# Reordering the MoE expert passes: light experts moved to passes 1, 2 and the last, with a new rank-to-pass map in the routing code

A Trainium2 kernel in raw Bass, reviewed for correctness before it was run.

## The reference

~~~python
import math
import jax, jax.numpy as jnp
from jax import lax
import numpy as np
D_MODEL = 1024
BATCH = 1
SEQ = 256
DEPTH = 2
CHUNK = 64
N_META = 16
Q_BLOCK = 128
EPS = 1e-6
ROPE_THETA = 10000.0
RET_HEADS = 4
RET_QK_DIM = 128
RET_V_DIM = 128
RET_QK_W = RET_HEADS * RET_QK_DIM
RET_WIDTH = RET_HEADS * RET_V_DIM
MLA_HEADS = 4
MLA_NOPE = 128
MLA_ROPE = 64
MLA_V = 128
MLA_Q_RANK = 256
MLA_KV_RANK = 128
MLA_WIDTH = MLA_HEADS * MLA_V
MIX_WIDTH = RET_WIDTH + MLA_WIDTH
IN_SIZES = (RET_QK_W, RET_QK_W, RET_WIDTH, RET_WIDTH, MLA_Q_RANK, MLA_KV_RANK, MLA_ROPE)
D_IN = sum(IN_SIZES)
IN_SPLITS = tuple(int(s) for s in np.cumsum(IN_SIZES)[:-1])
D_FF = 3584
N_EXPERTS = 8
TOP_K = 2
N_DENSE = (DEPTH + 1) // 2
N_MOE = DEPTH // 2
kernel_name = "hybrid_retention_mla_moe_chunk_causal"
def rms_norm(x, g):
    xf = x.astype(jnp.float32)
    y = xf * lax.rsqrt(jnp.mean(xf * xf, axis=-1, keepdims=True) + EPS)
    return (y * g.astype(jnp.float32)).astype(x.dtype)
def head_rms(t):
    tf = t.astype(jnp.float32)
    return (tf * lax.rsqrt(jnp.mean(tf * tf, axis=-1, keepdims=True) + EPS)).astype(t.dtype)
def to_heads(t, h):
    b, l, _ = t.shape
    return t.reshape(b, l, h, -1).transpose(0, 2, 1, 3)
def from_heads(t):
    b, h, l, d = t.shape
    return t.transpose(0, 2, 1, 3).reshape(b, l, h * d)
def rope(t, pos):
    d = t.shape[-1]
    inv = ROPE_THETA ** (-jnp.arange(0, d, 2, dtype=jnp.float32) / d)
    ang = pos[:, None] * inv[None, :]
    cos, sin = jnp.cos(ang), jnp.sin(ang)
    tf = t.astype(jnp.float32)
    t1, t2 = tf[..., : d // 2], tf[..., d // 2:]
    out = jnp.concatenate([t1 * cos - t2 * sin, t1 * sin + t2 * cos], axis=-1)
    return out.astype(t.dtype)
def chunk_end(p):
    if p < N_META:
        return N_META
    return N_META + ((p - N_META) // CHUNK + 1) * CHUNK
def retention(q, k, v):
    b, h, l, dk = q.shape
    dv = v.shape[-1]
    dt = q.dtype
    pad = (-N_META) % CHUNK
    padw = ((0, 0), (0, 0), (pad, 0), (0, 0))
    q, k, v = jnp.pad(q, padw), jnp.pad(k, padw), jnp.pad(v, padw)
    lp = l + pad
    nc = lp // CHUNK
    qc = q.reshape(b, h, nc, CHUNK, dk)
    kc = k.reshape(b, h, nc, CHUNK, dk)
    vc = v.reshape(b, h, nc, CHUNK, dv)
    log_gamma = jnp.log1p(-jnp.exp2(-5.0 - jnp.arange(h, dtype=jnp.float32)))
    idx = jnp.arange(CHUNK, dtype=jnp.float32)
    dist = jnp.abs(idx[:, None] - idx[None, :])
    decay_in = jnp.exp(log_gamma[:, None, None] * dist).astype(dt)
    xi = jnp.exp(log_gamma[:, None] * (idx + 1.0)).astype(dt)
    zeta = jnp.exp(log_gamma[:, None] * (CHUNK - 1.0 - idx)).astype(dt)
    g_chunk = jnp.exp(log_gamma * CHUNK).astype(dt)
    scores = jnp.einsum('bhncd,bhnsd->bhncs', qc, kc) * decay_in[None, :, None]
    y_intra = jnp.einsum('bhncs,bhnse->bhnce', scores, vc)
    kv_chunk = jnp.einsum('bhnsd,bhnse->bhnde', kc * zeta[None, :, None, :, None], vc)
    def step(state, kv):
        return g_chunk[None, :, None, None] * state + kv, state
    s0 = jnp.zeros((b, h, dk, dv), dt)
    _, s_prev = lax.scan(step, s0, jnp.moveaxis(kv_chunk, 2, 0))
    y_inter = jnp.einsum('bhncd,nbhde->bhnce', qc, s_prev) * xi[None, :, None, :, None]
    y = (y_intra + y_inter).reshape(b, h, lp, dv)
    return y[:, :, pad:]
def latent_attention(c_q, c_kv, k_rope, q_norm, w_uq, kv_norm, w_ukv, pos, chunk_ids):
    l = c_q.shape[1]
    q = to_heads(rms_norm(c_q, q_norm) @ w_uq, MLA_HEADS)
    q_nope, q_pe = q[..., :MLA_NOPE], rope(q[..., MLA_NOPE:], pos)
    kv = to_heads(rms_norm(c_kv, kv_norm) @ w_ukv, MLA_HEADS)
    k_nope, v = kv[..., :MLA_NOPE], kv[..., MLA_NOPE:]
    k_pe = rope(k_rope, pos)
    scale = (MLA_NOPE + MLA_ROPE) ** -0.5
    outs = []
    for q0 in range(0, l, Q_BLOCK):
        q1 = min(q0 + Q_BLOCK, l)
        kend = min(chunk_end(q1 - 1), l)
        s = (jnp.einsum('bhqd,bhkd->bhqk', q_nope[:, :, q0:q1], k_nope[:, :, :kend])
             + jnp.einsum('bhqd,bkd->bhqk', q_pe[:, :, q0:q1], k_pe[:, :kend])) * scale
        mask = chunk_ids[q0:q1, None] >= chunk_ids[None, :kend]
        s = jnp.where(mask, s.astype(jnp.float32), -jnp.inf)
        p = jax.nn.softmax(s, axis=-1).astype(v.dtype)
        outs.append(jnp.einsum('bhqk,bhkd->bhqd', p, v[:, :, :kend]))
    return jnp.concatenate(outs, axis=2)
def swiglu(h, w_gate, w_up, w_down):
    return (jax.nn.silu(h @ w_gate) * (h @ w_up)) @ w_down
def moe_swiglu(h, router_w, w_gate, w_up, w_down):
    logits = (h @ router_w).astype(jnp.float32)
    top_val, top_idx = lax.top_k(logits, TOP_K)
    gates = jax.nn.softmax(top_val, axis=-1)
    gate_dense = jnp.sum(jax.nn.one_hot(top_idx, N_EXPERTS, dtype=jnp.float32) * gates[..., None], axis=-2)
    gate_dense = gate_dense.astype(h.dtype)
    out = jnp.zeros_like(h)
    for e in range(N_EXPERTS):
        out = out + gate_dense[..., e:e + 1] * swiglu(h, w_gate[e], w_up[e], w_down[e])
    return out
def setup_inputs(seed: int = 0) -> dict:
    key = jax.random.key(seed)
    ks = jax.random.split(key, 24)
    f32 = jnp.float32
    def nrm(k, shape, fan_in):
        return jax.random.normal(k, shape, f32) * (fan_in ** -0.5)
    def gain(k, shape):
        return 1.0 + 0.02 * jax.random.normal(k, shape, f32)
    return {
        "x": jax.random.normal(ks[0], (BATCH, SEQ, D_MODEL), f32),
        "meta_tokens": jax.random.normal(ks[1], (N_META, D_MODEL), f32),
        "attn_norm": gain(ks[2], (DEPTH, D_MODEL)),
        "w_in": nrm(ks[3], (DEPTH, D_MODEL, D_IN), D_MODEL),
        "q_norm": gain(ks[4], (DEPTH, MLA_Q_RANK)),
        "w_uq": nrm(ks[5], (DEPTH, MLA_Q_RANK, MLA_HEADS * (MLA_NOPE + MLA_ROPE)), MLA_Q_RANK),
        "kv_norm": gain(ks[6], (DEPTH, MLA_KV_RANK)),
        "w_ukv": nrm(ks[7], (DEPTH, MLA_KV_RANK, MLA_HEADS * (MLA_NOPE + MLA_V)), MLA_KV_RANK),
        "ret_out_gain": gain(ks[8], (DEPTH, RET_WIDTH)),
        "mla_out_gain": gain(ks[9], (DEPTH, MLA_WIDTH)),
        "w_out": nrm(ks[10], (DEPTH, MIX_WIDTH, D_MODEL), MIX_WIDTH),
        "ffn_norm": gain(ks[11], (DEPTH, D_MODEL)),
        "dense_w_gate": nrm(ks[12], (N_DENSE, D_MODEL, D_FF), D_MODEL),
        "dense_w_up": nrm(ks[13], (N_DENSE, D_MODEL, D_FF), D_MODEL),
        "dense_w_down": nrm(ks[14], (N_DENSE, D_FF, D_MODEL), D_FF),
        "router_w": nrm(ks[15], (N_MOE, D_MODEL, N_EXPERTS), D_MODEL),
        "moe_w_gate": nrm(ks[16], (N_MOE, N_EXPERTS, D_MODEL, D_FF), D_MODEL),
        "moe_w_up": nrm(ks[17], (N_MOE, N_EXPERTS, D_MODEL, D_FF), D_MODEL),
        "moe_w_down": nrm(ks[18], (N_MOE, N_EXPERTS, D_FF, D_MODEL), D_FF),
        "final_norm": gain(ks[19], (D_MODEL,)),
    }
def reference(x, meta_tokens, attn_norm, w_in, q_norm, w_uq, kv_norm, w_ukv,
              ret_out_gain, mla_out_gain, w_out, ffn_norm, dense_w_gate, dense_w_up,
              dense_w_down, router_w, moe_w_gate, moe_w_up, moe_w_down, final_norm):
    b = x.shape[0]
    meta = jnp.broadcast_to(meta_tokens.astype(x.dtype)[None], (b, N_META, x.shape[-1]))
    h_res = jnp.concatenate([meta, x], axis=1)
    l = h_res.shape[1]
    p_int = jnp.arange(l, dtype=jnp.int32)
    pos = p_int.astype(jnp.float32)
    chunk_ids = jnp.where(p_int < N_META, 0, 1 + (p_int - N_META) // CHUNK)
    for layer in range(DEPTH):
        hn = rms_norm(h_res, attn_norm[layer])
        proj = hn @ w_in[layer]
        r_q, r_k, r_v, r_g, c_q, c_kv, k_rope = jnp.split(proj, IN_SPLITS, axis=-1)
        rq = rope(to_heads(r_q, RET_HEADS), pos) * (RET_QK_DIM ** -0.5)
        rk = rope(to_heads(r_k, RET_HEADS), pos)
        rv = to_heads(r_v, RET_HEADS)
        y_ret = from_heads(head_rms(retention(rq, rk, rv)))
        y_ret = y_ret * ret_out_gain[layer] * jax.nn.silu(r_g)
        y_mla = latent_attention(c_q, c_kv, k_rope, q_norm[layer], w_uq[layer],
                                 kv_norm[layer], w_ukv[layer], pos, chunk_ids)
        y_mla = from_heads(head_rms(y_mla)) * mla_out_gain[layer]
        mixed = jnp.concatenate([y_ret, y_mla], axis=-1) @ w_out[layer]
        h_res = h_res + mixed
        hn = rms_norm(h_res, ffn_norm[layer])
        li = layer // 2
        if layer % 2 == 0:
            ff = swiglu(hn, dense_w_gate[li], dense_w_up[li], dense_w_down[li])
        else:
            ff = moe_swiglu(hn, router_w[li], moe_w_gate[li], moe_w_up[li], moe_w_down[li])
        h_res = h_res + ff
    out = rms_norm(h_res, final_norm)
    return out[:, N_META:]
_drawn_inputs = setup_inputs
def setup_inputs(seed=0):
    import zlib
    import numpy as np
    out = dict(_drawn_inputs(seed))
    spreads = {}
    factors = {'ret_out_gain': 4.641, 'final_norm': 8.163, 'q_norm': 3.572, 'ffn_norm': 3.396}
    for name, (base, spread) in spreads.items():
        noise = np.random.default_rng([zlib.crc32(name.encode()), seed]).standard_normal(out[name].shape)
        drawn = base * np.exp(spread * noise) if base else spread * noise
        out[name] = __import__('jax').numpy.asarray(drawn.astype(out[name].dtype))
    for name, factor in factors.items():
        out[name] = (out[name] * factor).astype(out[name].dtype)
    return out
~~~

## The kernel before

This version passed the check below.

Parts that the change does not touch are left out, as marked.

~~~python
from contextlib import ExitStack
import numpy as np
import concourse.bass as bass
from concourse import mybir
F32 = mybir.dt.float32
F32R = mybir.dt.float32r
I32 = mybir.dt.int32
ALU = mybir.AluOpType
ACT = mybir.ActivationFunctionType
AX = mybir.AxisListType
P = 128
D = 1024
DK = D // P
META = 16
FRAMES = 256
L = META + FRAMES
CHUNK = 64
EPS = 1e-6
HEADS = 4
QR, KVR = 256, 128
ROPE = 64
SCALE = (P + ROPE) ** -0.5
DFF = 3584
EXPERTS = 8
CAP = 96
TOK = 32
TILES_OF = CAP // TOK
SMALL = CAP - TOK
LIGHT = range(TILES_OF - SMALL // TOK, TILES_OF)
LIGHTS = 3
LIGHT_AT = [EXPERTS - 1 - 2 * r for r in range(LIGHTS)]
BIG = 1e30
SCRATCH = 13632
GAIN_AT = 10144
UNIT = 2048
SLOTS = 6
HSLOTS = 3
MOE_SLOTS = SLOTS + 2 * HSLOTS + 4
UQ_COLS, UKV_COLS = 1536, 1024
DECAY, MASK = 384, 416
T1_COLS, T2_COLS = HEADS * DECAY + MASK, L
ATTN_UNITS = 18
CHUNKS = DFF // 256
FFN_UNITS = 3 * CHUNKS
DENSE_AT = ATTN_UNITS
ATTN1_AT = ATTN_UNITS + FFN_UNITS
MOE_AT = 2 * ATTN_UNITS + FFN_UNITS
FF_GROUPS = 4
FQ = DFF // (4 * FF_GROUPS)
FF_TILES = 4 * FQ // P
EXPERT_UNITS = FF_GROUPS * (DK + (FF_TILES + 1) // 2)
N_UNITS = MOE_AT + EXPERTS * EXPERT_UNITS
ROUNDS = -(-FRAMES // CAP)
PASSES = ROUNDS * EXPERTS
SLOT_COLS = PASSES + 1
UP_BANKS = [(0, 1, 2), (3, 4, 0), (1, 2, 3), (4, 0, 1)]
DOWN_BANKS = (5, 6, 7)
U_UQ, U_UKV, U_RV, U_RG, U_T1, U_RG2, U_T2, U_WO = 6, 7, 8, 10, 11, 12, 13, 14
G_ATTN, G_FFN, G_RET, G_MLA, G_Q, G_KV, G_COLS = 0, 16, 32, 40, 48, 52, 54
C_COS, C_SIN, C_COS64, C_SIN64 = 0, L, 2 * L, 3 * L
C_ID = 4 * L
C_TRI, C_IOTA = C_ID + P, C_ID + 2 * P
C_LOW = C_IOTA + P
C_ROW = C_LOW + EXPERTS * EXPERTS
C_QUARTER = C_ROW + HEADS * P
C_COLS = C_QUARTER + 1
TILES = [(META, P), (META + P, P), (0, META)]
OUTS = (["ckv", "kpe", "cq0", "cq1", "q0", "q1", "sckv", "scq", "q2", "q3", "k0", "k1", "k2", "k3",
         "qpe0", "qpe1", "qn0", "qn1", "qn2", "qn3", "kn0", "kn1", "kn2", "kn3", "v0", "v1", "v2",
         "rT0", "rT1", "rT2", "rT3", "rv0", "rv1", "rv2", "g0", "yM0", "g1", "yM1", "g2", "yM2", "yM3", "yR0", "sM", "yR1", "yR2", "bM0", "bM1", "bM2", "bM3",
         "yR3", "g3", "sR", "bR0", "bR1", "bR2", "bR3"])
N_OUTS = len(OUTS)
PROB_TILES = [(P, 0, META + P), (P, META + P, MASK), (META, MASK, MASK + META)]
SCORE_BANKS = [6, 7, 4, 5]
GROUPS = [(0, 4), (4, 6), (6, 7), (7, 8)]
ROPES = ["kpe", "q0", "q1", "q2", "q3", "k0", "k1", "k2", "k3", "qpe0", "qpe1"]
N_ROPES = len(ROPES)
DIRECT = (U_UQ, U_UKV, U_T1, U_T2)
def ffn_order():
    order = [("g", 0), ("u", 0)]
    for c in range(1, CHUNKS):
        order += [("g", c), ("u", c), ("d", c - 1)]
    return order + [("d", CHUNKS - 1)]
def moe_order():
    def up(g):
        return [("w", g, k) for k in range(DK)]
    def down(g):
        return [("d", g, i) for i in range((FF_TILES + 1) // 2)]
    return up(0) + up(1) + up(2) + up(3) + down(0) + down(1) + down(2) + down(3)
FFN_ORDER = ffn_order()
FFN_POS = {key: n for n, key in enumerate(FFN_ORDER)}
MOE_ORDER = moe_order()
MOE_POS = {key: m for m, key in enumerate(MOE_ORDER)}
def moe_cols(key):
    return 8 * FQ if key[0] == "w" else D * min(2, FF_TILES - 2 * key[2])
def is_direct(n):
    return (n - (ATTN1_AT if n >= ATTN1_AT else 0)) in DIRECT
PIECES = [(0, slice(j * 512, (j + 1) * 512), j, j == 3) for j in range(4)]
PIECES += [(1, slice(j * 1024, (j + 1) * 1024), 3, j == 1) for j in range(2)]
SPLIT_OF = {}
DIRECT_OF = {}
for _n in range(MOE_AT):
    _t = DIRECT_OF if is_direct(_n) else SPLIT_OF
    _t[_n] = len(_t)
MOE_SPLIT = len(SPLIT_OF)
UNIT_OF = {v: k for k, v in SPLIT_OF.items()}
def build(nc, stream, h0, gains, router_w, fnorm, consts, out):
    with ExitStack() as ctx:
        def sb(name, shape, dt=F32):
            return ctx.enter_context(nc.sbuf_tensor(name, shape, dt))
        def sem(name):
            return ctx.enter_context(nc.semaphore(name))
        ring_at = -(-nc.sbuf_base // 32) * 32
        ring = sb("ring", [P, SLOTS, UNIT])
        w_hi = sb("w_hi", [P, HSLOTS, UNIT], F32R)
        w_lo = sb("w_lo", [P, HSLOTS, UNIT], F32R)
        moe_ring = nc.alloc_sbuf_tensor_at("moe_ring", [P, SLOTS + 2 * HSLOTS, UNIT], F32, offset=ring_at)
        hT = sb("hT", [P, DK, L])
        sq = sb("sq", [P, 8 * L])
        sq3 = sq[:, :].rearrange("p (k t) -> p k t", k=8)
        scratch = sb("scratch", [P, SCRATCH])
        parts_at = -(-nc.sbuf_base // 32) * 32
        parts = sb("parts", [P, 24 * L], F32R)
        parts_ring = nc.alloc_sbuf_tensor_at("parts_ring", [P, 24 * L], F32, offset=parts_at)
        half_a, half_b, half_c = [
            [parts[:, a:a + 4 * L].rearrange("p (k t) -> p k t", k=4) for a in (at, at + 4 * L)] for at in (0, 8 * L, 16 * L)]
        ad = parts[:, 16 * L:24 * L].rearrange("p (b f t) -> p b f t", b=4, f=2)
        ad_hi, ad_lo = [ad[:, 0], ad[:, 1]], [ad[:, 2], ad[:, 3]]
        rows_in_halves = [(half_b, half_c), (half_b, half_a), (half_b, half_a)]
        mla_parts, ret_parts = [half_a, half_c], [half_c, half_a]
        g_sb = sb("g_sb", [P, G_COLS])
        c_sb = sb("c_sb", [P, C_COLS])
        rw_sb = sb("rw_sb", [P, DK, EXPERTS])
        rw_gain = sb("rw_gain", [P, DK, EXPERTS])
        ones = sb("ones", [P, P])[:, :]
        warm = sb("warm", [P, 1])
        eps_sb = sb("eps_sb", [P, 1])
        nmx = sb("nmx", [P, HEADS, 3])
        sums = sb("sums", [P, HEADS, 3])
        rounds_sb = sb("rounds_sb", [P, 2], I32)
        r_row = sb("r_row", [P, L])
        cos_r, sin_r = sb("cos_r", [P, L]), sb("sin_r", [P, L])
        slot_sb = sb("slot_sb", [P, TILES_OF, SLOT_COLS, 3], I32)
        slot_gate = sb("slot_gate", [P, SLOT_COLS, TILES_OF])
        slot_norm = sb("slot_norm", [P, SLOT_COLS, TILES_OF])
        slot_tok = sb("slot_tok", [P, SLOT_COLS, 2, TILES_OF])
        row_f = sb("row_f", [P, TILES_OF, SLOT_COLS])
        row_of = sb("row_of", [P, TILES_OF, SLOT_COLS], I32)
        order_sb = sb("order_sb", [P, EXPERTS, 1], I32)
        at_pass = sb("at_pass", [P, EXPERTS])
        key, least = sb("key", [P, EXPERTS]), sb("least", [P, EXPERTS])
        norm_now = sb("norm_now", [P, TILES_OF])
        tok_pair = sb("tok_pair", [P, 4, 3], I32)
        tok_slot = sb("tok_slot", [P, 4], I32)
        hn_rows = nc.dram_tensor("hn_rows", (FRAMES, D), F32).ap()
        acc_rows = nc.dram_tensor("acc_rows", (FRAMES, D), F32).ap()
        slot_rows = nc.dram_tensor("slot_rows", (CAP * SLOT_COLS, 3), I32).ap()
        at = [0]
        def carve(n):
            a = scratch[:, at[0]:at[0] + n]
            at[0] += n
            assert at[0] <= SCRATCH, at[0]
            return a
        def carve3(a, b):
            return carve(a * b).rearrange("p (a b) -> p a b", a=a)
        qT, kT, rg = carve3(HEADS, L), carve3(HEADS, L), carve3(HEADS, L)
        qn, kn = carve3(HEADS, L), carve3(HEADS, L)
        rv, vm = carve3(3, 512), carve3(3, 512)
        qpe, kpe, ckv, cq = carve3(2, L), carve(L), carve(L), carve3(2, L)
        raw = carve3(3, L)
        turned = rg[:, 0:3, :]
        rot = carve(L)
        std = carve3(HEADS, L)
        STx, STy = carve3(2, DECAY), carve3(2, L)
        at[0] = 0
        a_dense, sil_dense = carve3(2, L), carve3(2, L)
        at[0] = 0
        acc = carve3(2, D)
        sil_moe = carve3(TILES_OF, FQ)
        ye = carve3(TILES_OF, 256)
        G = carve3(2, CAP)
        graded = carve(512)
        route = carve3(EXPERTS, 2)
        far = carve3(2, EXPERTS)
        logit, sel, gate = carve3(2, EXPERTS), carve3(2, EXPERTS), carve3(2, EXPERTS)
        cmp_a, cmp_b = carve3(2 * EXPERTS, EXPERTS), carve3(2 * EXPERTS, EXPERTS)
        rank = carve3(2, EXPERTS)
        oh1, oh2 = carve3(2, EXPERTS), carve3(2, EXPERTS)
        v12 = carve3(2, 4)
        cnt, v_total = carve(4), carve(EXPERTS)
        fin = carve3(2, 4)
        res = carve3(2, D)
        dev_tok = carve3(2, 4)
        h_flat = hT[:, :, :].rearrange("p k t -> p (k t)")
        xt = h_flat[:, 0:TILES_OF * DK * TOK].rearrange("p (s c) -> p s c", s=TILES_OF)
        a_moe = h_flat[:, TILES_OF * DK * TOK:TILES_OF * (DK * TOK + FQ)].rearrange("p (s c) -> p s c", s=TILES_OF)
        ht_flat = carve(FF_GROUPS * TILES_OF * FQ + TOK)
        ht = ht_flat[:, 0:FF_GROUPS * TILES_OF * FQ].rearrange("p (b s c) -> p b s c", b=FF_GROUPS, s=TILES_OF)
        assert at[0] <= GAIN_AT
        gain_row = scratch[:, GAIN_AT:GAIN_AT + D]
        x_rows = scratch[:, GAIN_AT + D:GAIN_AT + D + TILES_OF * 256].rearrange("p (s c) -> p s c", s=TILES_OF)
# ... lines 202 to 212 left out
        banks = ctx.enter_context(nc.psum_tensor("bank", [P, 8, 512], F32))
# ... lines 214 to 364 left out
        def _(pool):
# ... lines 366 to 411 left out
            pool.dma_start(hn_rows.rearrange("(t p) d -> p t d", t=2), res_quarters[:, :, :]).then_inc(hn_out, 16)
            step(nc.gpsimd.tensor_scalar(place, route[:, 0:EXPERTS, 0:2].rearrange("p e t -> p t e"), float(SLOT_COLS), None, ALU.mult))
            pool.wait_ge(order_ready, 1)
            step(nc.gpsimd.tensor_tensor(place, place, at_pass[:, :].unsqueeze(1).to_broadcast([P, 2, EXPERTS]), ALU.add))
            pick(slot_f[:, :, 0:1], placed, oh1, place)
            pick(slot_f[:, :, 1:2], placed, oh2, place)
            step(nc.gpsimd.tensor_scalar(slot_up, slot_f, float(CAP * SLOT_COLS), float(EXPERTS - CAP * SLOT_COLS), ALU.is_ge, ALU.mult))
            step(nc.gpsimd.tensor_scalar(slot_up2, slot_f, float(2 * CAP * SLOT_COLS), float(EXPERTS - CAP * SLOT_COLS), ALU.is_ge, ALU.mult))
            step(nc.gpsimd.tensor_tensor(slot_up, slot_f, slot_up, ALU.add))
            step(nc.gpsimd.tensor_tensor(slot_up, slot_up, slot_up2, ALU.add))
# ... lines 422 to 446 left out
            step(nc.gpsimd.tensor_copy(slot_tok[:, :, 0, :].unsqueeze(3), by_pass[:, :, :, 0:1]))
            nc.gpsimd.tensor_scalar(slot_tok[:, :, 1, :], slot_tok[:, :, 0, :], float(P), None, ALU.subtract).then_inc(gates_ready, 1)
            pool.wait_ge(gates_ready, 3)
            pool.wait_ge(hn_out, 16)
# ... lines 451 to 484 left out
        def _(pe):
# ... lines 486 to 891 left out
            for it in range(EXPERTS - 2):
                expert(it, tiles=LIGHT if it in LIGHT_AT else range(TILES_OF), first=it == 0)
            pe.wait_ge(rounds_ready, 1)
            last = pe.value_load(rounds_sb[0:1, 1:2], min_val=EXPERTS - 1, max_val=PASSES - 1)
# ... lines 896 to 899 left out
        def _(act):
            A = nc.scalar.activation
# ... lines 902 to 1173 left out
        def _(dve):
            V = nc.vector
# ... lines 1176 to 1299 left out
                rope(6)
                rope(7)
                for r in range(8, N_ROPES):
                    rope(r)
                low(b + 6)
                dve.wait_ge(ones_set, 4)
                arrived(dve, u0 + U_T1)
                for h in range(HEADS - 1):
                    mask_max(h)
                    if h < 2:
                        low(b + 7 + h)
                normalise(0)
                mask_max(HEADS - 1)
                for h in range(1, HEADS):
                    normalise(h)
                for t in range(3):
                    o = o_(f"rv{t}", layer)
                    dve.wait_ge(out_done, o + 1)
                    V.tensor_copy(rv[:, t, :], bank[o % 4][:, :]).then_inc(rv_kept, 1)
                low(b + 9)
                low(b + 10)
                low(b + 11)
                arrived(dve, u0 + U_T2)
                decay(0)
                decay(1)
                decay(2)
                dve.wait_ge(out_free, o_("sM", layer) + 1)
                V.reciprocal(sq3[:, 0, f0:L], sq3[:, 0, f0:L]).then_inc(pack_ready, 1)
                decay(3)
                dve.wait_ge(out_free, o_("g2", layer) + 1)
                V.tensor_tensor(rg[:, 0:3, f0:L], rg[:, 0:3, f0:L], r_row[:, f0:L].unsqueeze(1).to_broadcast([P, 3, L - f0]),
                                ALU.mult).then_inc(rg_scaled, 1)
                for h in range(HEADS):
                    m = qn[:, h, f0:L]
                    dve.wait_ge(out_free, o_(f"bM{h}", layer) + 1)
                    x = V.scalar_tensor_tensor(out=m, in0=m, scalar=gain(G_MLA + 4 * layer + h), in1=std[:, h, f0:L],
                                               op0=ALU.mult, op1=ALU.mult)
                    if h % 2:
                        x.then_inc(mixf_ready, 1)
                rest_latent(0)
                rest_latent(1)
                dve.wait_ge(out_free, o_("g3", layer) + 1)
                V.tensor_tensor(rg[:, 3, f0:L], rg[:, 3, f0:L], r_row[:, f0:L], ALU.mult).then_inc(rg_scaled, 1)
                dve.wait_ge(out_free, o_("sR", layer) + 1)
                V.reciprocal(sq3[:, 2, f0:L], sq3[:, 2, f0:L]).then_inc(pack_ready, 1)
                low(b + 12)
                dve.wait_ge(silu_g, layer + 1)
                for h in range(HEADS):
                    m = qT[:, h, f0:L]
                    x = V.scalar_tensor_tensor(out=m, in0=m, scalar=gain(G_RET + 4 * layer + h), in1=rg[:, h, f0:L],
                                               op0=ALU.mult, op1=ALU.mult)
                link(x)
                for h in range(HEADS):
                    dve.wait_ge(out_free, o_(f"bR{h}", layer) + 1)
                    V.tensor_tensor(qT[:, h, f0:L], qT[:, h, f0:L], std[:, h, f0:L], ALU.mult).then_inc(mixf_ready, 1)
                    if h:
                        rest(h - 1)
                rest(HEADS - 1)
                p0 = f0
                for d in range(DK):
                    if layer == 0 and d == 6:
                        row_low(1, 3)
                        row_low(1, 4)
                    dve.wait_ge(wo_done, DK * layer + d + 1)
                    V.tensor_tensor(hT[:, d, p0:L], hT[:, d, p0:L], bank[(d + 4) % 8][:, p0:L], ALU.add).then_inc(h_added, 1)
                    if layer == 0 and 2 <= d < 5:
                        row_low(1, d - 2)
                    elif layer == 0 and d == 6:
                        row_low(1, 5)
                    if d == 6 and layer == 1:
                        gained(0)
                    if d == 2 or (d == 4 and layer == 0):
                        low(b + 12 + d // 2)
                    if layer == 0 and d == 5:
                        half_squares(1)
                if layer == 0:
                    row_low(1, 6)
                    low(b + 15)
                    row_low(1, 7)
                    sum_squares(1)
            def gained(part):
                dve.wait_ge(gain_in, 16)
                s = slice(part * 512, (part + 1) * 512)
                for t in range(2):
                    dve.wait_ge(tok_free, 2 * part + t + 1)
                    V.tensor_tensor(res[:, t, s], acc[:, t, s], gain_row[:, s], ALU.mult).then_inc(gained_ready, 1)
            def dense():
                def add(c, ds):
                    for d in ds:
                        dve.wait_ge(d_done, c * DK + d + 1)
                        if d == 0:
                            dve.wait_ge(h_added, 8 + c * DK)
                        V.tensor_tensor(hT[:, d, :], hT[:, d, :], bank[4 + d % 4][:, 0:L], ALU.add).then_inc(h_added, 1)
                for m, (kind, c) in enumerate(FFN_ORDER):
                    n = SPLIT_OF[DENSE_AT] + m + HSLOTS
                    if kind == "g":
                        dve.wait_ge(g_done, c + 1)
                        V.tensor_tensor(sil_dense[:, 0, :], bank[0][:, 0:L], r_row[:, :], ALU.mult)
                        V.tensor_tensor(sil_dense[:, 1, :], bank[1][:, 0:L], r_row[:, :], ALU.mult).then_inc(g_scaled, 1)
                    if kind == "u":
                        dve.wait_ge(silu_done, c + 1)
                        link(V.tensor_tensor(sil_dense, sil_dense, r_row[:, :].unsqueeze(1).to_broadcast([P, 2, L]), ALU.mult))
                        if c:
                            dve.wait_ge(a_ready, c)
                        dve.wait_ge(gu_done, c + 1)
                        V.tensor_tensor(a_dense[:, 0, :], bank[2][:, 0:L], sil_dense[:, 0, :], ALU.mult)
                        V.tensor_tensor(a_dense[:, 1, :], bank[3][:, 0:L], sil_dense[:, 1, :], ALU.mult).then_inc(af_ready, 1)
                        if c:
                            add(c - 1, range(4))
                        dve.wait_ge(a_hi_ready, c + 1)
                        V.tensor_tensor(ad_lo[c % 2], a_dense, ad_hi[c % 2].bitcast(F32), ALU.subtract).then_inc(a_ready, 1)
                        if c:
                            add(c - 1, range(4, 8))
                    if m < FFN_UNITS - 2:
                        low(n)
                for d in range(DK):
                    add(CHUNKS - 1, (d,))
                    if d:
                        row_low(2, d - 1)
                row_low(2, DK - 1)
            def routing():
                E = EXPERTS
                dve.wait_ge(lg_done, 1)
                for t in range(2):
                    x = V.tensor_copy(logit[:, t, :], bank[6 + t][:, 0:E])
                link(x)
                la = logit.unsqueeze(2).to_broadcast([P, 2, E, E])
                lb = logit.unsqueeze(3).to_broadcast([P, 2, E, E])
                earlier = col(C_LOW, E * E).rearrange("p (a b) -> p a b", a=E).unsqueeze(1).to_broadcast([P, 2, E, E])
                ca, cb = [x.rearrange("p (t a) b -> p t a b", t=2) for x in (cmp_a, cmp_b)]
                V.tensor_tensor(ca, la, lb, ALU.is_gt)
                link(V.tensor_tensor(cb, la, lb, ALU.is_equal))
                link(V.tensor_tensor(cb, cb, earlier, ALU.mult))
                link(V.tensor_tensor(ca, ca, cb, ALU.add))
                link(V.tensor_reduce(rank, ca, axis=AX.X, op=ALU.add))
                link(V.tensor_scalar(sel, rank, 2.0, None, ALU.is_lt), sel_ready)
                dve.wait_ge(tok_square, 4)
                V.tensor_tensor(dev_tok[:, :, 2:3], dev_tok[:, :, 0:1], dev_tok[:, :, 1:2], ALU.add).then_inc(tok_sum, 1)
                V.tensor_scalar(far, sel, -4096.0, 4096.0, ALU.mult, ALU.add)
                V.tensor_scalar(oh1, rank, 0.0, None, ALU.is_equal)
                link(V.tensor_scalar(oh2, rank, 1.0, None, ALU.is_equal), ranked)
                dve.wait_ge(pos_done, 1)
                for t in range(2):
                    x = V.tensor_tensor(route[:, 0:E, t], far[:, t, :], bank[2][:, t * E:(t + 1) * E], ALU.add)
                link(x)
                dve.wait_ge(tok_std, 1)
                link(V.reciprocal(dev_tok[:, :, 3:4], dev_tok[:, :, 2:3]))
                for t in range(2):
                    x = V.tensor_scalar(G[:, t, :], col(C_IOTA, CAP), route[:, 0, t:t + 1], dev_tok[:, t, 3:4],
                                        ALU.is_equal, ALU.mult)
                x.then_inc(g_ready, 1)
                gained(1)
                dve.wait_ge(gexp_out, 1)
                link(V.tensor_scalar(v12[:, :, 3:4], v12[:, :, 2:3], 1.0, None, ALU.add))
                link(V.reciprocal(v12[:, :, 3:4], v12[:, :, 3:4]))
                V.tensor_tensor(v12[:, :, 2:3], v12[:, :, 2:3], v12[:, :, 3:4], ALU.mult).then_inc(gates_in, 1)
                ordering()
            def ordering():
                E = EXPERTS
                number, total = col(C_IOTA, E), bank[3][:, 0:E]
                size_rank, light, at = least[:, :], key[:, :], at_pass[:, :]
                by_size = cmp_a[:, 0:E, 0:E - 1]
                at_place = cmp_b[:, 0:E, :]
                dve.wait_ge(total_done, 1)
                link(V.scalar_tensor_tensor(out=key[:, :], in0=total, scalar=float(E), in1=number, op0=ALU.mult, op1=ALU.add))
                link(V.memset(key[:, 0:1], BIG))
                link(V.tensor_tensor(by_size, key[:, 1:E].unsqueeze(1).to_broadcast([P, E, E - 1]),
                                     key[:, :].unsqueeze(2).to_broadcast([P, E, E - 1]), ALU.is_lt))
                link(V.tensor_reduce(size_rank, by_size, axis=AX.X, op=ALU.add))
                V.tensor_scalar(light, size_rank, float(LIGHTS), float(CAP - SMALL), ALU.is_lt, ALU.mult)
                link(V.tensor_scalar(at, size_rank, float(E // 2), float(E - 1), ALU.is_ge, ALU.mult))
                link(V.scalar_tensor_tensor(out=at, in0=size_rank, scalar=-2.0, in1=at, op0=ALU.mult, op1=ALU.add))
                V.tensor_tensor(v_total, light, total, ALU.add)
                link(V.tensor_scalar(at, at, E - 1.0, None, ALU.add))
                V.tensor_reduce(cnt[:, 0:1], v_total, axis=AX.X, op=ALU.max)
                link(V.tensor_tensor(at_place, at.unsqueeze(1).to_broadcast([P, E, E]),
                                     number.unsqueeze(2).to_broadcast([P, E, E]), ALU.is_equal))
                V.tensor_scalar(cnt[:, 1:2], cnt[:, 0:1], float(CAP), float(PASSES - EXPERTS), ALU.is_gt, ALU.mult)
                V.tensor_scalar(cnt[:, 2:3], cnt[:, 0:1], float(CAP), float(ROUNDS - 1), ALU.is_gt, ALU.mult)
                link(V.tensor_tensor(at_place, at_place, number.unsqueeze(1).to_broadcast([P, E, E]), ALU.mult))
                V.tensor_scalar(rounds_sb[:, 1:2], cnt[:, 1:2], EXPERTS - 1.0, None, ALU.add)
                V.tensor_scalar(rounds_sb[:, 0:1], cnt[:, 2:3], 1.0, None, ALU.add).then_inc(rounds_ready, 1)
                link(V.tensor_reduce(v_total, at_place, axis=AX.X, op=ALU.add))
                V.scalar_tensor_tensor(out=at, in0=light, scalar=float(SLOT_COLS), in1=at, op0=ALU.mult, op1=ALU.add)
                link(V.tensor_copy(order_sb[:, :, 0], v_total), order_ready)
            def add_out(j):
                t, half = j % 2, j // 2
                dve.wait_ge(sc_out, half + 1)
                a = acc[:, t, half * 512:(half + 1) * 512].rearrange("p (q c) -> p q c", q=2)
                V.tensor_tensor(a, a, banks[:, 2 * half:2 * half + 2, t * 256:(t + 1) * 256], ALU.add).then_inc(acc_added, 1)
            def expert(it, final=False):
                if final:
                    dve.wait_ge(hn_out, 16)
                    for s in range(TILES_OF):
                        for t in range(2):
                            x = V.tensor_scalar(into_tokens[:, s, t * P:(t + 1) * P], col(C_IOTA), slot_tok[:, it, t, s:s + 1],
                                                slot_gate[:, it, s:s + 1], ALU.is_equal, ALU.mult)
                    x.then_inc(tokens_set, 1)
                for g in range(FF_GROUPS):
                    if g == 1:
                        dve.wait_ge(hn_out, 16)
                    for s in range(TILES_OF):
                        n = TILES_OF * g + s + 1
                        dve.wait_ge(e_silu, it * (FF_GROUPS * TILES_OF) + n)
                        V.scalar_tensor_tensor(out=a_moe[:, s, :], in0=bank[UP_BANKS[g][s]][:, FQ:2 * FQ], scalar=slot_norm[:, it, s:s + 1],
                                               in1=sil_moe[:, s, :], op0=ALU.mult, op1=ALU.mult).then_inc(e_af, 1)
                        dve.wait_ge(e_af, it * (FF_GROUPS * TILES_OF) + n)
                        V.transpose(ht[:, g, s, :], a_moe[:, s, :]).then_inc(ht_ready, 1)
                if final:
                    dve.wait_ge(acc_in, 16)
                    V.tensor_tensor(acc[:, :, :], acc[:, :, :], back[:, :, :], ALU.add).then_inc(back_added, 1)
                    return
                dve.wait_ge(w_used, it * EXPERT_UNITS + (MOE_SPLIT + MOE_POS["w", FF_GROUPS - 1, DK - 1] + 1))
                dve.wait_ge(gates_ready, 3)
                dve.wait_ge(rows_in, it * (16 * TILES_OF) + 16 * TILES_OF)
                for s in range(TILES_OF):
                    V.transpose(xt[:, s, :], x_rows[:, s, :]).then_inc(xg_ready, 1)
            link(V.memset(rot, 0.0))
            dve.wait_ge(gains_in, 16)
            for q in range(4):
                low_piece(PIECES[q])
                row_low(0, 2 * q)
                row_low(0, 2 * q + 1)
            low_piece(PIECES[4])
            low_piece(PIECES[5])
            half_squares(0)
            sum_squares(0)
            low(2)
            attention(0)
            row_scale(1)
            low(SPLIT_OF[DENSE_AT] + 2)
            dense()
            low(SPLIT_OF[ATTN1_AT] + 1)
            half_squares(2)
            sum_squares(2)
            low(SPLIT_OF[ATTN1_AT] + 2)
            attention(1)
            routing()
            dve.wait_ge(rounds_ready, 1)
            dve.wait_ge(table_set, 5)
            last = dve.value_load(rounds_sb[0:1, 1:2], min_val=EXPERTS - 1, max_val=PASSES - 1)
            with dve.Fori(0, last) as it:
                expert(it)
            expert(last, final=True)
            def eps_of(t):
                dve.wait_ge(fsq, t + 1)
                V.tensor_scalar(fin[:, t, 2:3], fin[:, t, 0:1], EPS, None, ALU.add).then_inc(fin_eps, 1)
            dve.wait_ge(y_tile, 1)
            V.tensor_copy(y_last[:, LIGHT[0], :], bank[DOWN_BANKS[LIGHT[0]]][:, 0:256]).then_inc(y_moved, 1)
            dve.wait_ge(fn_in, 16)
            dve.wait_ge(back_added, 1)
            add_out(0)
            add_out(1)
            eps_of(0)
            add_out(2)
            eps_of(1)
            add_out(3)
            for t in range(2):
                if t:
                    dve.wait_ge(acc_added, 4)
                    V.tensor_tensor(graded, acc[:, 1, 512:D], fn_sb[:, 512:D], ALU.mult).then_inc(graded_ready, 1)
                dve.wait_ge(fstd, t + 1)
                V.reciprocal(fin[:, t, 3:4], fin[:, t, 3:4]).then_inc(fin_scale, 1)
                dve.wait_ge(fin_scale, t + 1)
                c = slice(0, 512 if t else D)
                V.scalar_tensor_tensor(out=res[:, t, c], in0=acc[:, t, c], scalar=fin[:, t, 3:4], in1=fn_sb[:, c],
                                       op0=ALU.mult, op1=ALU.mult).then_inc(res_ready, 1)
def _tables():
    f = np.float32
    pos = np.arange(L, dtype=f)
    def angles(dim):
        inv = f(10000.0) ** (-np.arange(0, dim, 2, dtype=f) / f(dim))
        ang = (pos[:, None] * inv[None, :]).astype(f)
        return np.cos(ang).astype(f).T, np.sin(ang).astype(f).T
    c = np.zeros((P, C_COLS), f)
    cos, sin = angles(P)
    c[:, C_COS:C_COS + L], c[:, C_SIN:C_SIN + L] = np.tile(cos, (2, 1)), np.concatenate([-sin, sin])
    cos, sin = angles(ROPE)
    c[:, C_COS64:C_COS64 + L], c[:, C_SIN64:C_SIN64 + L] = np.tile(cos, (4, 1)), np.tile(np.concatenate([-sin, sin]), (2, 1))
    c[:, C_ID:C_ID + P] = np.eye(P)
    c[:, C_TRI:C_TRI + P] = np.triu(np.ones((P, P)), 1)
    c[:, C_IOTA:C_IOTA + P] = np.arange(P)
    c[:, C_QUARTER] = np.arange(P) // TOK
    c[:, C_LOW:C_ROW] = np.tril(np.ones((EXPERTS, EXPERTS)), -1).ravel()
    for h in range(HEADS):
        c[32 * h, C_ROW + h * P:C_ROW + (h + 1) * P] = 1.0
    gamma = np.log1p(-np.exp2(-5.0 - np.arange(HEADS, dtype=np.float64)))
    t1, t2 = np.zeros((P, T1_COLS), f), np.zeros((P, T2_COLS), f)
    j = np.arange(P)
    i = np.arange(2 * P)
    allowed = i[None, :] // CHUNK >= j[:, None] // CHUNK
    for h in range(HEADS):
        w = np.exp(gamma[h] * np.abs(i[None, :] - j[:, None])) * allowed * P ** -0.5
        t1[:, h * DECAY:h * DECAY + 2 * P] = w
        t1[:, h * DECAY + 2 * P:(h + 1) * DECAY] = w[:, :P]
        a = np.arange(L)
        t2[32 * h:32 * h + META] = np.exp(gamma[h] * np.abs(a[None, :] - np.arange(META)[:, None])) * P ** -0.5
    block = np.where(j[:, None] // CHUNK >= j[None, :] // CHUNK, 0.0, -BIG)
    m = t1[:, HEADS * DECAY:]
    m[:, META:META + P] = block
    m[:, META + P + META + P:] = block
    return c, t1, t2
def kernel(**inputs):
    import numpy as _np
    import concourse.bacc as _bacc
    from concourse import mybir as _mybir
    from concourse.bass_utils import run_bass_kernel_spmd as _run
    x = {k: _np.asarray(v) for k, v in inputs.items()}
    consts, t1, t2 = _tables()
    units = _np.zeros((N_UNITS, P, UNIT), _np.float32)
    def cols(w):
        return w.reshape(DK, P, 256).transpose(1, 0, 2).reshape(P, UNIT)
    for layer in range(2):
        at = 0 if layer == 0 else ATTN1_AT
        rq, rk, rv, rg, cq, ckv, kr = _np.split(x["w_in"][layer], [512, 1024, 1536, 2048, 2304, 2432], axis=1)
        units[at] = cols(_np.concatenate([ckv, kr, kr], axis=1))
        units[at + 1] = cols(cq)
        for i in range(2):
            units[at + 2 + i] = cols(rq[:, 256 * i:256 * (i + 1)])
            units[at + 4 + i] = cols(rk[:, 256 * i:256 * (i + 1)])
            units[at + U_RV + i] = cols(rv[:, 256 * i:256 * (i + 1)])
            units[at + (U_RG, U_RG2)[i]] = cols(rg[:, 256 * i:256 * (i + 1)])
        uq = x["w_uq"][layer].reshape(QR, HEADS, P + ROPE)
        uq = _np.concatenate([uq[:, :, P:].reshape(QR, HEADS * ROPE), uq[:, :, :P].reshape(QR, HEADS * P)], axis=1)
        units[at + U_UQ, :, :UQ_COLS] = uq.reshape(2, P, 768).transpose(1, 0, 2).reshape(P, UQ_COLS)
        ukv = x["w_ukv"][layer].reshape(KVR, HEADS, 2, P).transpose(0, 2, 1, 3)
        units[at + U_UKV, :, :UKV_COLS] = ukv.reshape(KVR, UKV_COLS)
        units[at + U_T1, :, :T1_COLS], units[at + U_T2, :, :T2_COLS] = t1, t2
        for i in range(4):
            units[at + U_WO + i] = cols(x["w_out"][layer][:, 256 * i:256 * (i + 1)])
    def ffn(at, gate, up, down):
        for n, (kind, c) in enumerate(FFN_ORDER):
            if kind == "d":
                units[at + n] = down[256 * c:256 * (c + 1)].reshape(2, P, D).transpose(1, 0, 2).reshape(P, UNIT)
            else:
                units[at + n] = cols((gate if kind == "g" else up)[:, 256 * c:256 * (c + 1)])
    ffn(DENSE_AT, x["dense_w_gate"][0], x["dense_w_up"][0], x["dense_w_down"][0])
    for e in range(EXPERTS):
        gate, up = [x[n][0, e].reshape(DK, P, FF_GROUPS, 4, FQ) for n in ("moe_w_gate", "moe_w_up")]
        down = x["moe_w_down"][0, e].reshape(FF_GROUPS, 4, FF_TILES, TOK, D)
        for m, (kind, g, i) in enumerate(MOE_ORDER):
            if kind == "w":
                w = _np.stack([y[i, :, g] for y in (gate, up)], axis=2)
            else:
# ... lines 1644 to 1656 left out
    args = [nc.dram_tensor(k, v.shape, _mybir.dt.float32, kind="ExternalInput").ap() for k, v in arrays.items()]
    args.append(nc.dram_tensor("out", (FRAMES, D), _mybir.dt.float32, kind="ExternalOutput").ap())
# ... lines 1659 to 1662 left out
~~~

## The change

The kernel runs expert 0 first and orders the others by how many tokens they drew, so that the three smallest can run with two 32-slot tiles instead of three. The change moves those light passes from 7, 5 and 3 to 7, 1 and 2. The smallest expert keeps the last pass, and every other expert takes its size rank as its pass number. The affine map with its two-branch correction is replaced by an equality, an add, and a memset that pins expert 0 to pass 0.

~~~diff
--- before.py
+++ after.py
@@ -27,9 +27,9 @@
 TILES_OF = CAP // TOK
 SMALL = CAP - TOK
 LIGHT = range(TILES_OF - SMALL // TOK, TILES_OF)
 LIGHTS = 3
-LIGHT_AT = [EXPERTS - 1 - 2 * r for r in range(LIGHTS)]
+LIGHT_AT = [EXPERTS - 1, *range(1, LIGHTS)]
 BIG = 1e30
 SCRATCH = 13632
 GAIN_AT = 10144
 UNIT = 2048
@@ -1466,12 +1466,12 @@
                 link(V.tensor_tensor(by_size, key[:, 1:E].unsqueeze(1).to_broadcast([P, E, E - 1]),
                                      key[:, :].unsqueeze(2).to_broadcast([P, E, E - 1]), ALU.is_lt))
                 link(V.tensor_reduce(size_rank, by_size, axis=AX.X, op=ALU.add))
                 V.tensor_scalar(light, size_rank, float(LIGHTS), float(CAP - SMALL), ALU.is_lt, ALU.mult)
-                link(V.tensor_scalar(at, size_rank, float(E // 2), float(E - 1), ALU.is_ge, ALU.mult))
-                link(V.scalar_tensor_tensor(out=at, in0=size_rank, scalar=-2.0, in1=at, op0=ALU.mult, op1=ALU.add))
                 V.tensor_tensor(v_total, light, total, ALU.add)
-                link(V.tensor_scalar(at, at, E - 1.0, None, ALU.add))
+                link(V.tensor_scalar(at, size_rank, 0.0, E - 1.0, ALU.is_equal, ALU.mult))
+                link(V.tensor_tensor(at, at, size_rank, ALU.add))
+                link(V.memset(at[:, 0:1], 0.0))
                 V.tensor_reduce(cnt[:, 0:1], v_total, axis=AX.X, op=ALU.max)
                 link(V.tensor_tensor(at_place, at.unsqueeze(1).to_broadcast([P, E, E]),
                                      number.unsqueeze(2).to_broadcast([P, E, E]), ALU.is_equal))
                 V.tensor_scalar(cnt[:, 1:2], cnt[:, 0:1], float(CAP), float(PASSES - EXPERTS), ALU.is_gt, ALU.mult)
~~~

## The check

The check is the build for the chip, then a run in the instruction-level simulator with its race detector on. The run must end, and the outputs must be finite and agree with the reference within bounds. The ways it can end:

A. it passes
B. a data race: two accesses to the same memory (SBUF, PSUM or DRAM) that nothing orders, a PSUM bank conflict among them
C. a semaphore race: a wait that different increments can meet, or an increment or clear that is not ordered with a wait and can change what the wait sees
D. deadlock or hang: instructions wait on each other for ever, whether the build finds the cycle, the simulator stops, or the run times out
E. NaN or inf turns up in an output or on the way
F. wrong values: finite, but they differ from the reference by more than the check allows
G. a read of memory that was never written or still holds another tile's data, or an access out of bounds
H. the build refuses the kernel: no space, an operand or instruction that the hardware rules do not allow, or a check of the builder such as low-precision accumulation
I. the chip stops the program with an error

## The review, before the run

**The map.** `key[:, 0:1]` is set to `BIG`, so expert 0 gets `size_rank` 7 and the others get 0 to 6.
- `(size_rank == 0) * 7` followed by `+ size_rank` sends rank 0 to 7, ranks 1..6 to 1..6, and expert 0 to 7.
- `memset(at[:, 0:1], 0.0)` then sends expert 0 to 0. The result is a permutation of 0..7.
- Light experts are ranks 0, 1 and 2, hence passes 7, 1 and 2. `LIGHT_AT = [EXPERTS - 1, *range(1, LIGHTS)]` is [7, 1, 2], which agrees.
- Pass 7 stays light, so the final pass needs no new treatment. Pass 0 stays full, so the first pass still fills all three tiles' banks before a light pass skips tile 0. Wrong values from the map are unlikely.

**Chain of `at`.** The equality, the add and the memset are each inside `link(...)`, so each sees the one before it. `at_place` reads `at` after the memset's link. The later `at = light * SLOT_COLS + at` is published by the linked `order_sb` copy with `order_ready`, as before.

**`light` and `v_total`: the place of least trust.** `light` is `key[:, :]`. The new order is:

`V.tensor_scalar(light, size_rank, float(LIGHTS), float(CAP - SMALL), ALU.is_lt, ALU.mult)`
`V.tensor_tensor(v_total, light, total, ALU.add)`
`link(V.tensor_scalar(at, size_rank, 0.0, ...))`

The write of `light` carries no link and no increment. The very next Vector instruction reads the same 8 columns of `key`.

In the old text two linked instructions on `at` stood between them. The link after the first held the engine until it had completed, and with it the earlier `light` write. The change removed both and put their replacements after `v_total`, so nothing orders this read after that write.

Program order on the engine does not count. The Trainium skill's page "VectorE: DVE Perf Modes" says the pipeline drain does not make a same-engine read-after-write safe without a semaphore or an intervening op.

The kernel follows that rule elsewhere:
- `a_moe` increments `e_af`, and the same engine waits `e_af` before the transpose.
- `fin_scale` is incremented and waited on by the Vector engine itself.
- `dve.wait_ge(back_added, 1)` and `dve.wait_ge(acc_added, 4)` are self-waits too.
- The dense adds wait `h_added` on their own engine.

The race detector should report an unordered write and read of `key`. On a chip, stale data there would feed `cnt` and the overflow decision in `rounds_sb`.

**Other accesses checked.**
- The write of `light` over `key`: the readers of the old key in `by_size` finished under the links of `by_size` and `size_rank`. Safe.
- `v_total` to `cnt[:, 0:1]`: three links stand between them. Safe.
- `cnt[:, 0:1]` to `cnt[:, 1:2]`: the link on `at_place` stands between them. `cnt` to `rounds_sb` has the link on the second `at_place`. Safe.
- `v_total` overwritten by the last reduce: its earlier reader is behind two links. Safe.
- `total` in bank 3 is now read earlier in the chain, which only shortens its life. Its producer is covered by `total_done`.
- `order_ready` and `rounds_ready` keep the same increments and waits. The self-link count goes from three to three, so later link targets do not shift.
- Shapes are all [P, 8] fp32 with a [P, 1] memset, and every operand starts at partition 0. The builder should accept them.
- Numerics use small integers exact in fp32. The fallback test `light + total > CAP` is unchanged.
- In a light pass, skipped tile 0 reads banks that pass 0 wrote, so they hold finite data.

**Chances.** A 6%, B 88%, C 1%, D 1%, E 1%, F 2%, G 0.5%, H 0.5%, I 0%.

Forecast: B

## The result

The version failed with a data race.

~~~text
RaceCondition: Single-core race (core 0)
READ(key) without proper synchronization with prior op WRITE(key) which is DVE instruction #575, but this READ is only synchronized with DVE instructions through #574.
Prior Instruction I-14479 : DVE TensorScalarPtr wait:S[vector_link]>=101 out=[dt.float32@key_set:[[8, 128], [1, 8]]] in=[dt.float32@least_set:[[8, 128], [1, 8]], 3, 32] op0=AluOpType.is_lt reverse0=False op1=AluOpType.mult reverse1=False apply_transpose=False is_tensor_scalar_addr=False is_scalar_tensor_tensor=False is_tensor_tensor_scan=False negate_second_output=False 
Current Instruction I-14480 : DVE TensorTensor out=[dt.float32@scratch_set+4588:[[13632, 128], [1, 8]]] in=[dt.float32@key_set:[[8, 128], [1, 8]], dt.float32@bank_set+1536:[[4096, 128], [1, 8]]] op=AluOpType.add 
~~~

## The repair

A later version passed the same check. Against the failing version:

~~~diff
--- before.py
+++ after.py
@@ -1461,20 +1461,20 @@
                 by_size = cmp_a[:, 0:E, 0:E - 1]
                 at_place = cmp_b[:, 0:E, :]
                 dve.wait_ge(total_done, 1)
                 link(V.scalar_tensor_tensor(out=key[:, :], in0=total, scalar=float(E), in1=number, op0=ALU.mult, op1=ALU.add))
                 link(V.memset(key[:, 0:1], BIG))
                 link(V.tensor_tensor(by_size, key[:, 1:E].unsqueeze(1).to_broadcast([P, E, E - 1]),
                                      key[:, :].unsqueeze(2).to_broadcast([P, E, E - 1]), ALU.is_lt))
                 link(V.tensor_reduce(size_rank, by_size, axis=AX.X, op=ALU.add))
                 V.tensor_scalar(light, size_rank, float(LIGHTS), float(CAP - SMALL), ALU.is_lt, ALU.mult)
+                link(V.tensor_scalar(at, size_rank, 0.0, E - 1.0, ALU.is_equal, ALU.mult))
                 V.tensor_tensor(v_total, light, total, ALU.add)
-                link(V.tensor_scalar(at, size_rank, 0.0, E - 1.0, ALU.is_equal, ALU.mult))
                 link(V.tensor_tensor(at, at, size_rank, ALU.add))
                 link(V.memset(at[:, 0:1], 0.0))
                 V.tensor_reduce(cnt[:, 0:1], v_total, axis=AX.X, op=ALU.max)
                 link(V.tensor_tensor(at_place, at.unsqueeze(1).to_broadcast([P, E, E]),
                                      number.unsqueeze(2).to_broadcast([P, E, E]), ALU.is_equal))
                 V.tensor_scalar(cnt[:, 1:2], cnt[:, 0:1], float(CAP), float(PASSES - EXPERTS), ALU.is_gt, ALU.mult)
                 V.tensor_scalar(cnt[:, 2:3], cnt[:, 0:1], float(CAP), float(ROUNDS - 1), ALU.is_gt, ALU.mult)
                 link(V.tensor_tensor(at_place, at_place, number.unsqueeze(1).to_broadcast([P, E, E]), ALU.mult))
                 V.tensor_scalar(rounds_sb[:, 1:2], cnt[:, 1:2], EXPERTS - 1.0, None, ALU.add)
~~~

## Why

**The fault.** Two neighbouring Vector instructions share the eight columns of `key`, and nothing orders them. `light` is another name for that buffer: `size_rank, light, at = least[:, :], key[:, :], at_pass[:, :]`. The failing version has:

- `V.tensor_scalar(light, size_rank, float(LIGHTS), float(CAP - SMALL), ALU.is_lt, ALU.mult)`, with no `link`;
- `V.tensor_tensor(v_total, light, total, ALU.add)`, directly after it.

**How the message comes about.** The tool's prior instruction is the first of these: an `is_lt`, `mult` write to `key_set`. It carries `wait:S[vector_link]>=101`. The linked instruction before it in the code is the `tensor_reduce` into `size_rank`, so that wait fits the reduce's link. The write is DVE instruction #575.

The current instruction is the add of `key_set` and bank 3 (`bank_set+1536` is 3 × 512). It is printed with no wait at all, so the engine is known complete only "through #574". The write it depends on is one later, and the detector stops.

In the version before the change, the same unlinked write was followed by two linked instructions on `at`, and only then by the add. A wait on a later link also covers earlier instructions of the engine, as the tool's wording "through #574" implies, so the write of `light` was covered without a link of its own. The change deleted those two instructions and placed the new equality, add and memset after `v_total`. The number of links on the changed lines stayed at three, but none was left between the writer and the reader.

**The repair.** It moves one line. `link(V.tensor_scalar(at, size_rank, 0.0, E - 1.0, ALU.is_equal, ALU.mult))` now stands between the write of `light` and the add. That instruction touches neither `key` nor `v_total`; it reads `size_rank` and writes `at`. Its link comes after the `light` write in the engine's order, so the add now starts with the write known complete.

This is a cure, not a silenced check, because a real wait stands between producer and consumer. It adds no semaphore increment. Two links, on the `at` add and on the memset, still separate `v_total` from the reduce into `cnt[:, 0:1]`.

Linking the `light` write itself would order the same pair at the price of one more link (not run).

**What has nothing to do with it.** The repair leaves `LIGHT_AT`, the equality, the add and the memset's value as they were, and that version passed. The new rank-to-pass map was therefore not at fault.

**What is not settled.** The definition of `link` is among the lines left out. That it increments `vector_link` and waits for it is read from the printed wait and from the repair's success. The failing run stopped at the race, so it does not show what values the add would have read.

## On a chip

It could do harm: the Trainium skill's page "VectorE: DVE Perf Modes" reports stale reads on trn2 between two consecutive Vector instructions with no semaphore, and this pair has that form, though this kernel was not run on a chip. By the code, a wholly stale `key` holds `BIG` in column 0, so `cnt[:, 0:1]` would exceed `CAP` and `rounds_sb` would ask for all `PASSES` even if no expert had overflowed. Whether the extra passes would also spoil the output depends on lines left out.

## The review in hindsight

The review was right, on the exact pair the tool named. The deciding step was to resolve `light` to `key` and compare the neighbours of that write in both versions: "In the old text two linked instructions on `at` stood between them." From there it saw that the change had "put their replacements after `v_total`", while the count of links stayed the same.

It also closed the rival suspicion, wrong values, by working the map out rank by rank. The repaired version's pass bears that out.

One step could have gone further. It said stale data "would feed `cnt` and the overflow decision" but did not put the value in: column 0 of the old key is `BIG`, which points to a spurious overflow.

## What to carry to other kernels

When a change removes or moves a synchronised instruction, list every earlier unsynchronised write of that engine whose completion it was covering, and find what covers each one now. An equal number of links before and after proves nothing; check whether one lies between each writer and its reader. Resolve alias names to their buffers first, and do not take program order on the Vector engine as ordering a read after a write.
